# A change to a kernel

A Trainium2 kernel in raw Bass. Each change is traced through the code before it is run; then its result is given, and at the end why.

## The inputs

From the reference program:

~~~python
D_MODEL = 1024
BATCH = 1
SEQ = 512
DEPTH = 1
D_MIX = D_MODEL
D_A = D_MIX // 2
D_B = D_MIX - D_A
CHUNK = 128
H_A = 4
HD_A = D_A // H_A
H_B = 4
HD_B = D_B // H_B
CONV_W = 31
D_FF = 4 * D_MODEL
IN_COLS = 2 * D_A + 2 * D_B
EPS = 1e-6
HEAD_DIM = 64
DSA_HEADS = 8
DIFF_HEADS = 4
DIFF_DIM = 64
IDX_HEADS = 8
IDX_DIM = 64
TOPK_MAX = 256
D_FF_2 = 4 * D_MODEL
ROPE_THETA = 10000.0
Q_BLOCK = 128
NEG = -1e30
DSA_W = DSA_HEADS * HEAD_DIM
DIFF_W = DIFF_HEADS * 2 * DIFF_DIM
MIX_W = DSA_W + DIFF_W
IN_SIZES = (DSA_W, DSA_W, DSA_W,
            IDX_HEADS * IDX_DIM, IDX_DIM, IDX_HEADS,
            DIFF_W, DIFF_W, DIFF_W)
IN_COLS_2 = int(sum(IN_SIZES))
SPLIT_POINTS = tuple(int(v) for v in np.cumsum(IN_SIZES)[:-1])
f32 = jnp.float32
_drawn_inputs = setup_inputs
def setup_inputs(seed=0):
    out = dict(first_inputs(seed))
    for name, value in second_inputs(seed + 1).items():
        if name != "x":
            out[name + "_2"] = value
    return out
def setup_inputs(seed=0):
    import zlib
    import numpy as np
    out = dict(_drawn_inputs(seed))
    spreads = {}
    factors = {'sgu_ln_g': 9.54,
     'sgu_ln_b': 23.607,
     'conv_ln_b': 3.391,
     'g_post_mix_2': 3.989,
     'g_pre_mlp_2': 12.617,
     'g_post_mlp_2': 45.136,
     'g_diff_sub_2': 12.129,
     'lambda_q1_2': 43.528,
     'lambda_k1_2': 200.0,
     'lambda_q2_2': 2.781,
     'sgu_b': 3.059}
    for name, (base, spread) in spreads.items():
        noise = np.random.default_rng([zlib.crc32(name.encode()), seed]).standard_normal(out[name].shape)
        drawn = base * np.exp(spread * noise) if base else spread * noise
        out[name] = __import__('jax').numpy.asarray(drawn.astype(out[name].dtype))
    for name, factor in factors.items():
        out[name] = (out[name] * factor).astype(out[name].dtype)
    return out
~~~

## The kernel

This version passes the check below. Parts that the changes do not touch are left out, as marked.

~~~python
from contextlib import ExitStack
import math
import numpy as np
import concourse.bass as bass
from concourse import mybir
F32 = mybir.dt.float32
F32R = mybir.dt.float32r
ALU = mybir.AluOpType
ACT = mybir.ActivationFunctionType
P = 128
D = 1024
S = 512
KT = D // P
TB = S // P
FF = 4 * D
FT = FF // P
FH = FT // 2
# ... lines 18 to 30 left out
SLOTS = 4
WARM_MIDDLE = 3
POOL_TILES = 2
C_GLU = 0
# ... lines 35 to 38 left out
C_IDXK = C_FF1 + 4 * FH
C_QI = C_IDXK + 1
# ... lines 41 to 46 left out
C_FF2 = C_OUT2 + 8
CHUNKS = C_FF2 + 4 * FH
# ... lines 49 to 56 left out
DIFF_TILES = DIFF_HEADS * TB
PAIRS = HEADS // 2
TILES = DIFF_TILES + PAIRS * TB
SPREAD_AT = {14: 0, 15: 1, 19: 2, 20: 3}
# ... lines 61 to 98 left out
def build(nc, a):
    ctx = ExitStack()
    with ctx:
# ... lines 102 to 113 left out
        xh = sb("xh", [P, KT, S], F32R)
        xl = sb("xl", [P, KT, S], F32R)
        raw = [sb(f"raw{i}", [P, 1024]) for i in range(SLOTS)]
        wh = [sb(f"wh{i}", [P, 1024], F32R) for i in range(SLOTS)]
        wl = [sb(f"wl{i}", [P, 1024], F32R) for i in range(SLOTS)]
        uh_at = place[0]
        uh = sb("uh", [P, FH, S], F32R)
        ul_at = place[0]
        ul = sb("ul", [P, FH, S], F32R)
        ident = sb("ident", [P, P])
        ones = sb("ones", [P, P])
        center = sb("center", [P, P])
        mask = sb("mask", [P, S])
        inv = sb("inv", [P, 2])
        eps = sb("eps", [P, TB])
        cols = sb("cols", [P, NCOLS])
        rb = sb("rb", [P, S])
        ss = sb("ss", [P, S])
        sq = [sb(f"sq{i}", [P, S]) for i in range(2)]
        sd = sb("sd", [P, 8])
# ... lines 134 to 138 left out
        ss2 = tmp[2]
# ... lines 140 to 183 left out
        bank = [ctx.enter_context(nc.psum_tensor(f"bank{i}", [P, S], F32)) for i in range(8)]
        NB = bank[7]
# ... lines 186 to 198 left out
        sums_done, sd_ready, rn_ready, bc_done, bc_used = (
            sem("sums_done"), sem("sd_ready"), sem("rn_ready"), sem("bc_done"), sem("bc_used"))
        xh_ready, xl_ready, sq_ready, sq_added = sem("xh_ready"), sem("xl_ready"), sem("sq_ready"), sem("sq_added")
# ... lines 202 to 212 left out
        mixa_high, mixa_low, mixb_high, mixb_low = (
            sem("mixa_high"), sem("mixa_low"), sem("mixb_high"), sem("mixb_low"))
# ... lines 215 to 228 left out
        ym_gained, y_scaled, y_gained, x4_ready, x4_kept = (
            sem("ym_gained"), sem("y_scaled"), sem("y_gained"), sem("x4_ready"), sem("x4_kept"))
# ... lines 231 to 282 left out
        def _(pool):
            nc.gpsimd.memset(ident[:], 0.0).then_inc(consts_ready, 1)
            nc.gpsimd.memset(mask[:], 0.0).then_inc(consts_ready, 1)
# ... lines 286 to 293 left out
            nc.gpsimd.memset(ones[:], 1.0).then_inc(consts_ready, 1)
            nc.gpsimd.memset(inv[:, 0:1], 1.0 / D).then_inc(consts_ready, 1)
            nc.gpsimd.memset(inv[:, 1:2], 1.0 / P).then_inc(consts_ready, 1)
            nc.gpsimd.memset(eps[:], EPS).then_inc(consts_ready, 1)
            nc.gpsimd.memset(gpad[:, :, 0:PAD], 0.0).then_inc(consts_ready, 1)
            def high(c):
                nc.gpsimd.tensor_scalar(wh[c][:], raw[c][:], 1.0, 1.0, ALU.mult, ALU.mult).then_inc(high_ready, 1)
# ... lines 301 to 304 left out
            for i in range(2):
# ... lines 306 to 312 left out
                nc.gpsimd.tensor_tensor(wl[0][:, half_chunk], raw[0][:, half_chunk], wh[0][:, half_chunk].bitcast(F32),
# ... lines 314 to 322 left out
            def split_rounds(first, last):
                with pool.Fori(first, last) as i:
                    for c in range(SLOTS):
                        pool.wait_ge(raw_loaded[c], i * 16 + 16)
                        pool.wait_ge(chunk_done, i * SLOTS + (c - SLOTS + 1))
                        pool.sem_inc(slot_open, 1)
                        high(c)
                        pool.wait_ge(high_ready, i * SLOTS + (c + 1))
                        low(c)
            def split_chunk(n):
                pool.wait_ge(raw_loaded[n % SLOTS], 16 * (n // SLOTS + 1))
                pool.wait_ge(chunk_done, n - SLOTS + 1)
                high(n % SLOTS)
                pool.wait_ge(high_ready, n + 1)
                low(n % SLOTS)
            def head_low2(h):
                pool.wait_ge(xh_ready, 3 * KT + h + 1)
                nc.gpsimd.tensor_tensor(xl[:, 4 + h], kept[h][:], xh[:, 4 + h].bitcast(F32), ALU.subtract
                                        ).then_inc(xl_ready, 1)
# ... lines 342 to 345 left out
            def head_low(h):
                pool.wait_ge(mixb_high, h + 1)
                nc.gpsimd.tensor_tensor(ul[:, 4 + h], tmb[2 + h % 2][:], uh[:, 4 + h].bitcast(F32), ALU.subtract
                                        ).then_inc(mixb_low, 1)
            pool_taps = [0]
            def conv_taps(n):
                for t in range(pool_taps[0], pool_taps[0] + n):
                    src, w = gpad[:, 3, t:t + S], col("conv_w", 3 * TAPS + t)
                    out = ss if t else conv_p
# ... lines 355 to 357 left out
                        pool.wait_ge(conv_pool, t)
                    nc.gpsimd.tensor_scalar(out[:], src, w, None, ALU.mult).then_inc(conv_pool if t == 0 else tap_ready, 1)
                    if t:
                        pool.wait_ge(tap_ready, t)
# ... lines 362 to 367 stand in the diff
                    nc.gpsimd.tensor_tensor(vg[:, t], vg[:, t], rows[:, ROW_LNB:ROW_LNB + S], ALU.add
                                            ).then_inc(v_done, 1)
            after_chunk = {C_GLU + 7: (lambda: glu(1),), C_V + 1: (lambda: glu(2),), C_U: (lambda: glu(3),),
                           C_U + 2: (lambda: head_low(0),), C_U + 3: (lambda: conv_taps(2),),
# ... lines 372 to 376 left out
            for n in range(SLOTS, C_FF1):
                split_chunk(n)
                for job in after_chunk.get(n, ()):
                    job()
            last_round = (C_OUT2 + 3) // SLOTS
            split_rounds(C_FF1 // SLOTS, last_round)
            for n in range(last_round * SLOTS, last_round * SLOTS + SLOTS):
                split_chunk(n)
# ... lines 385 to 392 stand in the diff
            for j in range(POOL_TILES):
                k = KT - POOL_TILES + j
                nc.gpsimd.tensor_tensor(y[:, k], y[:, k], rb[:], ALU.mult).then_inc(pool_result, 1)
                pool.wait_ge(pool_result, 2 * j + 1)
                nc.gpsimd.tensor_tensor(x[:, k], x[:, k], y[:, k], ALU.add).then_inc(pool_result, 1)
        @block.tensor
        def _(pe):
            mm = nc.tensor.matmul
            def three(out, wh_, wl_, mh, ml, start, stop):
                mm(out, wh_, mh, start=start, stop=False)
                mm(out, wh_, ml, start=False, stop=False)
                return mm(out, wl_, mh, start=False, stop=stop)
            def chunk_transposed(s, out, mh, ml, operand=None, tiles0=0, start=True, stop=True, hooks={}):
                for k in range(8):
                    if operand is not None:
                        pe.wait_ge(operand[0], operand[1] + k + 1)
                    ks = slice(k * P, k * P + P)
                    last = three(out, wh[s][:, ks], wl[s][:, ks], mh[:, tiles0 + k], ml[:, tiles0 + k],
                                 start and k == 0, stop and k == 7)
                    if k in hooks:
                        hooks[k]()
                last.then_inc(chunk_done, 1)
            def group_natural(n0, b0, before, between=()):
                for j in range(4):
                    s = (n0 + j) % SLOTS
                    pe.wait_ge(split_ready, n0 + j + 1)
                    for t in range(TB):
                        out = bank[(b0 + t) % 4][:]
                        ts = slice(t * P, t * P + P)
                        if j == 0:
                            pe.wait_ge(evacuated, before + t + 1)
                        for kk in range(2):
                            k = 2 * j + kk
                            ws = slice(kk * 512, kk * 512 + 512)
                            mm(out, xh[:, k, ts], wh[s][:, ws], start=k == 0, stop=False)
                            mm(out, xh[:, k, ts], wl[s][:, ws], start=False, stop=False)
                            last = mm(out, xl[:, k, ts], wh[s][:, ws], start=False, stop=k == 7)
# ... lines 430 to 434 left out
            def several(n0, banks, tiles0, between=None, evacuated_before=None, lag=0):
                for turn in range(8 + lag * (len(banks) - 1)):
                    for c, b in enumerate(banks):
                        k = turn - lag * c
                        if not 0 <= k < 8:
                            continue
                        s = (n0 + c) % SLOTS
                        ks = slice(k * P, k * P + P)
                        pe.wait_ge(xh_ready, tiles0 + k + 1)
                        if n0 + c == 0 and k == 0:
                            pe.wait_ge(half_split, 1)
                        if k == (4 if n0 + c == 0 else 0):
                            pe.wait_ge(split_ready, n0 + c + 1)
                        if k == 0 and evacuated_before is not None:
                            pe.wait_ge(evacuated, evacuated_before + c + 1)
                        mm(bank[b][:], wh[s][:, ks], xh[:, k], start=k == 0, stop=False)
                        mm(bank[b][:], wl[s][:, ks], xh[:, k], start=False, stop=False)
                    for c, b in enumerate(banks):
                        k = turn - lag * c
                        if not 0 <= k < 8:
                            continue
                        s = (n0 + c) % SLOTS
                        pe.wait_ge(xl_ready, tiles0 + k + 1)
                        last = mm(bank[b][:], wh[s][:, k * P:k * P + P], xl[:, k], start=False, stop=k == 7)
                        if k == 7:
                            last.then_inc(chunk_done, 1)
                    if between is not None:
                        between(turn)
            def norm_sums(i, src, which, ready, count, src2=None):
                if i >= 1:
                    pe.wait_ge(bc_used, i)
                pe.wait_ge(ready, count)
                for t in range(TB):
                    last = mm(NB[:, t:t + 1], src[:, t * P:t * P + P], inv[:, which:which + 1],
                              start=True, stop=True)
                if src2 is not None:
                    for t in range(TB):
                        last = mm(NB[:, 4 + t:5 + t], src2[:, t * P:t * P + P], inv[:, which:which + 1],
                                  start=True, stop=True)
                last.then_inc(sums_done, 1)
            def head_sums(h):
                at = 4 * (h % 2)
                if h == 0:
                    pe.wait_ge(bc_used, 8)
                elif h == 2:
                    pe.wait_ge(bc_used, 10)
                pe.wait_ge(head_sq, 5 + h)
                pe.wait_ge(eps_scaled, h + 1)
                mm(NB[:, at:at + TB], ident[:], scaled_eps[:, TB * h:TB * h + TB], start=True, stop=False)
                for t in range(TB):
                    last = mm(NB[:, at + t:at + t + 1], sq[h % 2][:, t * P:t * P + P], inv[:, 1:2],
                              start=False, stop=t == TB - 1)
# ... lines 487 to 501 stand in the diff
                    last = mm(out[:, t * P:t * P + P], r[:, t:t + 1].to_broadcast([P, P]), ident[:],
                              start=True, stop=True)
                return last
            def norm_spread(i):
                pe.wait_ge(rn_ready, i + 1)
                r = rn1[:] if i == 6 else rn[:, 4:8] if i in (9, 11) else rn[:, 0:4]
                spread(NB, r).then_inc(bc_done, 1)
            def conv_center(h):
# ... lines 510 to 512 left out
                mm(bank[4][:], center[:], conv_a[:, h % 2], start=True, stop=False)
                if h == 3:
                    pe.wait_ge(conv_pool, POOL_TAPS)
                    mm(bank[4][:], center[:], conv_p[:], start=False, stop=False)
                mm(bank[4][:], center[:], conv_o[:, h % 2], start=False, stop=True).then_inc(centered, 1)
            def mix_tokens(h):
# ... lines 519 to 522 left out
                pe.wait_ge(evacuated, E_U + h + 1)
                out = bank[h]
                bias = rows[:, ROW_BS + h * P:ROW_BS + h * P + P].unsqueeze(1).to_broadcast([P, TB, P])
                mm(out[:].rearrange("p (a b) -> p a b", a=TB), ident[:], bias, start=True, stop=False)
                for c in range(TB):
# ... lines 528 to 538 stand in the diff
            chunk_transposed(3, bank[3][:], xh, xl, hooks={1: lambda: norm_spread(0)})
            for n in range(C_GLU + 4, C_V):
                pe.wait_ge(split_ready, n + 1)
                pe.wait_ge(evacuated, n - 3)
                chunk_transposed(n % SLOTS, bank[n % 4][:], xh, xl)
            group_natural(C_V, 0, E_V - 4, between=(lambda: conv_center(0), lambda: norm_sums(1, sq[0], 1, head_sq, 1),
                                                    lambda: norm_spread(1)))
            for m in range(4):
# ... lines 547 to 549 left out
                chunk_transposed(n % SLOTS, bank[m][:], xh, xl)
                if m == 1:
                    conv_center(1)
                if m == 2:
                    norm_sums(2, sq[1], 1, head_sq, 2)
            norm_spread(2)
            for h in range(4):
                mix_tokens(h)
            def out1_first(o):
                n = C_OUT1 + o // 2
                if o % 2 == 0:
                    pe.wait_ge(split_ready, n + 1)
                if o < 4:
                    pe.wait_ge(mixa_low, o + 1)
# ... lines 564 to 573 stand in the diff
                    c, i = divmod(3 * o + k, 8)
                    n = C_OUT1 + 4 + c
                    pe.wait_ge(split_ready, n + 1)
                    if k == 0:
                        pe.wait_ge(evacuated, E_OUT1 + o + 5)
                    pe.wait_ge(mixb_low, k + 1)
                    ws = slice(i * P, i * P + P)
                    last = three(bank[o % 4][:], wh[n % SLOTS][:, ws], wl[n % SLOTS][:, ws],
                                 uh[:, 4 + k], ul[:, 4 + k], k == 0, k == 2)
# ... lines 583 to 586 left out
            def out1_last(o):
# ... lines 588 to 593 left out
                if o >= 4:
                    pe.wait_ge(xl_ready, KT + o - 3)
                ws = slice(o * P, o * P + P)
                last = three(bank[X1_BANKS[o % 4]][:], wh[n % SLOTS][:, ws], wl[n % SLOTS][:, ws], uh[:, 7], ul[:, 7],
                             True, True)
                last.then_inc(chunk_done if o == 7 else part_done, 1)
            for o in range(8):
# ... lines 601 to 603 left out
                if o == 6:
                    norm_sums(3, sq[0], 1, head_sq, 3)
                if o == 7:
                    norm_spread(3)
# ... lines 608 to 612 left out
            norm_sums(4, sq[1], 1, head_sq, 4)
            out1_heads(4, range(3))
            norm_spread(4)
# ... lines 616 to 619 left out
            def feed_forward(c0, e0, down0, xl0, ul0, i, squares, together, between=None):
                for h in range(2):
                    up0 = c0 + 2 * FH * h
                    first = 0
                    if h == 0:
                        first = 1
                        several(up0, range(together), xl0, between, evacuated_before=e0 - 4)
                        sums_at, spread_at = (0, 2) if i == 5 else (2, 4)
                        norms = {sums_at: lambda: norm_sums(i, ss, 0, sq_added, squares),
                                 spread_at: lambda: norm_spread(i)}
                        for c in range(together, 4):
                            pe.wait_ge(split_ready, up0 + c + 1)
                            pe.wait_ge(evacuated, e0 + c - 3)
                            if c == 3 and i == 5:
                                pe.wait_ge(xl_ready, xl0 + KT)
                            chunk_transposed((up0 + c) % SLOTS, bank[c][:], xh, xl,
                                             hooks=norms if c == together else {})
                    with pe.Fori(first, FH // 4) as r:
                        for c in range(4):
                            pe.wait_ge(split_ready, r * 4 + (up0 + c + 1))
                            pe.wait_ge(evacuated, r * 4 + (e0 + h * FH + c - 3))
                            chunk_transposed((up0 + c) % SLOTS, bank[c][:], xh, xl)
                    dn0 = up0 + FH
                    for c in range(4):
# ... lines 644 to 647 left out
                        chunk_transposed((dn0 + c) % SLOTS, bank[4 + o][:], uh, ul, tiles0=8 * kk,
                                         operand=(ul_ready, ul0 + h * FH + 8 * kk) if o == 0 else None,
                                         start=kk == 0, stop=kk == 1)
                    with pe.Fori(1, 4) as r:
                        for c in range(4):
                            o, kk = divmod(c, 2)
                            pe.wait_ge(split_ready, r * 4 + (dn0 + c + 1))
                            if kk == 0:
                                pe.wait_ge(down_out, r * 2 + (down0 + 8 * h + o - 1))
# ... lines 657 to 666 stand in the diff
                    N = (tb + 1) * P
                    if i in (0, 4):
                        pe.wait_ge(rope_moved[i // 4], 16 * 8)
                    if i == 0:
# ... lines 671 to 673 left out
                        pe.wait_ge(bc_used, 8)
                    if i >= 4:
                        pe.wait_ge(relu_out, i - 3)
                    r = slice(64 * (h % 2), 64 * (h % 2) + 64)
# ... lines 678 to 685 stand in the diff
            norm_spread(7)
            project(C_QI + 2, 3)
            pe.wait_ge(evacuated, E_P2 + 1)
            for t in range(TB):
                last = nc.tensor.transpose(bank[6][:, t * 32:t * 32 + 32], tmp[3][64:96, t * P:t * P + P],
                                           ident[64:96, 64:96])
            last.then_inc(wi_transposed, 1)
            project(C_QI + 3, 4)
            project(C_QD, 5)
            for m in range(1, 7):
                project(C_QD + m, 5 + m)
                logits(4 * (m - 1))
            project(C_KD + 3, 12)
            group_natural(C_VD, 1, E_P2 + 9)
            group_natural(C_VA, 1, E_VD)
            def scores(n):
# ... lines 702 to 711 left out
                for e in range(2):
                    if n:
                        pe.wait_ge(shifted, 2 * n + e - 1)
                    r = slice(64 * e, 64 * e + 64)
                    mm(bank[4 + e][:, 0:N], q[r, h, tb * P:tb * P + P], k[r, h, 0:N],
                       start=True, stop=True).then_inc(scores_done, 1)
            def turn(n):
                diff, h, tb = tile_of(n)
                for e in turns_of(n):
# ... lines 721 to 726 left out
                    for j in range(tb + 1):
                        last = nc.tensor.transpose(out[:, j * P:j * P + P], probs[2 * (n % 3) + e][:, j * P:j * P + P],
                                                   ident[:])
                    last.then_inc(turned, 1)
            def values(n):
                diff, h, tb = tile_of(n)
                t = slice(tb * P, tb * P + P)
# ... lines 734 to 739 left out
                else:
# ... lines 741 to 743 left out
                    elif tb == 0:
                        pe.wait_ge(xl_ready, 3 * KT + 4 + h - 1)
                pe.wait_ge(pT_ready, turns_to(n))
                for j in range(tb + 1):
                    b = slice(j * P, j * P + P)
                    if diff:
                        last = mm(out, vd[:, j, h * P:h * P + P], pT[n % 2][0][:, b], start=j == 0, stop=j == tb)
                        continue
                    for e in range(2):
                        c = (2 * h + e) * HD
                        last = mm(out[64 * e:64 * e + 64], va[:, j, c:c + HD], pT[n % 2][e][:, b],
                                  start=j == 0, stop=j == tb)
                last.then_inc(pv_done, 1)
            def out2_part(o, k, slot, out):
                pe.wait_ge(xl_ready, 3 * KT + (k + 4) % 8 + 1)
                ws = slice(k % 4 * 256 + o % 2 * P, k % 4 * 256 + o % 2 * P + P)
                return three(out[:], wh[slot][:, ws], wl[slot][:, ws], xh[:, k], xl[:, k], k % 4 == 0, k % 4 == 3)
            def out2_piece(piece):
                o, k = divmod(piece, 4)
                n = C_OUT2 + o // 2
                if k == 0:
# ... lines 765 to 768 left out
                    if o == 1:
                        pe.wait_ge(xl_ready, 3 * KT + DIFF_HEADS)
# ... lines 771 to 775 left out
            def project_part(c, k0, k1):
# ... lines 777 to 780 left out
                for k in range(k0, k1):
                    ks = slice(k * P, k * P + P)
                    last = three(out[:], wh[slot][:, ks], wl[slot][:, ks], xh[:, k], xl[:, k], k == 0, k == 7)
                if k1 == 8:
                    last.then_inc(chunk_done, 1)
# ... lines 786 to 808 stand in the diff
                n = C_OUT2 + 4 + m
                pe.wait_ge(split_ready, n + 1)
                if m == 0 and ks[0] == 0:
                    pe.wait_ge(xl_ready, 3 * KT + 4 + 3)
# ... lines 813 to 822 left out
            out2(1, range(3))
            out2(0, range(3, 4))
            out2(1, range(3, 4))
            out2(2, range(4))
# ... lines 827 to 838 stand in the diff
        def _(act):
            A = nc.scalar.activation
            act.dma_start(cols[:], a["cols"]).then_inc(cols_loaded, 16)
            act.wait_ge(consts_ready, 11)
            A(soft[:, 0:1], eps[:, 0:1], ACT.Sqrt).then_inc(table_loaded, 1)
            def norm_sd(i):
                act.wait_ge(sums_done, i + 1 if i < 7 else i)
# ... lines 846 to 852 stand in the diff
            squares = [0]
            def square(src, scale=1.0):
                i = squares[0]
                if i >= 2:
                    act.wait_ge(sq_added, i - 1)
                A(sq[i % 2][:], src, ACT.Square, scale=scale).then_inc(sq_ready, 1)
                squares[0] += 1
            act.wait_ge(cols_loaded, 16)
            act.wait_ge(consts_ready, 11)
            for k in range(KT):
                act.wait_ge(x_loaded[k], 16)
                A(xh[:, k], x[:, k], ACT.Copy, scale=col("norm1", k)).then_inc(xh_ready, 1)
                if k >= 2:
                    act.wait_ge(xl_ready, k - 1)
                A(xg_bank[k % 2][:], x[:, k], ACT.Copy, scale=col("norm1", k)).then_inc(xg_ready, 1)
            for k in range(KT):
                if k >= 2:
                    act.wait_ge(sq_added, k - 1)
                A(sq_bank[k % 2][:], x[:, k], ACT.Square).then_inc(sq_ready, 1)
            squares[0] += KT
# ... lines 873 to 879 left out
            def head_in(h):
                act.wait_ge(centered, h + 1)
                if h >= 2:
                    act.wait_ge(bc_used, h)
                    act.wait_ge(sums_done, h)
                A(sq[h % 2][:], bank[4][:], ACT.Square).then_inc(head_sq, 1)
                A(cm[:, h % 2], bank[4][:], ACT.Copy).then_inc(cm_ready, 1)
            def head_out(h):
                act.wait_ge(bc_used, h + 2)
# ... lines 889 to 896 left out
                A(uh[:, 4 + h], out[:], ACT.Copy).then_inc(mixb_high, 1)
# ... lines 898 to 906 left out
            def a_high(h):
                act.wait_ge(mix_used, h + 1)
                A(uh[:, h], bank[h][:], ACT.Copy).then_inc(mixa_high, 1)
# ... lines 910 to 917 left out
            A(mvs[:, :, 2:3], mvs[:, :, 1:2], ACT.Sqrt, bias=eps[:, 0:1]).then_inc(v_std, 1)
# ... lines 919 to 930 left out
            A(soft[:, 0:1], eps[:, 0:1], ACT.Sqrt).then_inc(table_loaded, 1)
# ... lines 932 to 934 left out
            A(soft[:, 0:1], eps[:, 0:1], ACT.Sqrt).then_inc(table_loaded, 1)
# ... lines 936 to 938 left out
            A(soft[:, 0:1], eps[:, 0:1], ACT.Sqrt).then_inc(table_loaded, 1)
            for k in range(KT):
                act.wait_ge(x1_ready, k + 1)
                A(xh[:, k], x1_bank[k % 4][:], ACT.Copy, scale=col("norm2", k)).then_inc(xh_ready, 1)
# ... lines 943 to 961 left out
            for k in range(KT):
                act.wait_ge(down_out, 8 + k + 1)
                A(xh[:, k], x[:, k], ACT.Copy, scale=fgp[:, k:k + 1]).then_inc(xh_ready, 1)
# ... lines 965 to 968 left out
            A(sd[:, 4:8], rn[:, 4:8], ACT.Sqrt, bias=eps[:, 0:1]).then_inc(sd_ready, 1)
# ... lines 970 to 988 left out
            def relu(i0):
                for i in range(i0, i0 + 4):
# ... lines 991 to 994 left out
                    else:
                        act.wait_ge(sq_added, 4 * KT)
# ... lines 997 to 1025 left out
            def keep_turned(n):
                diff, h, tb = tile_of(n)
                N = (tb + 1) * P
                if n >= 2:
                    act.wait_ge(pv_done, n - 1)
                else:
                    act.wait_ge(score_step, 24)
                if n == DIFF_TILES:
                    act.wait_ge(pv_done, DIFF_TILES)
                for e in turns_of(n):
                    act.wait_ge(turned, turns_to(n - 1) + e + 1)
                    A(pT[n % 2][e][:, 0:N], bank[turn_bank[e]][:, 0:N], ACT.Copy).then_inc(pT_ready, 1)
            def keep_output(h):
# ... lines 1039 to 1044 left out
                A(kept[h][:], bank[1 if h == 3 else 6][:], ACT.Copy).then_inc(o_kept, 1)
                act.wait_ge(o_kept, h + 1)
                A(sq[h % 2][:], kept[h][:], ACT.Square).then_inc(head_sq, 1)
            def head_roots(n):
# ... lines 1049 to 1058 stand in the diff
                    act.wait_ge(bc_used, 9 + h)
                    A(xh[:, 4 + h], kept[h][:] if h < 2 else NB[:], ACT.Copy).then_inc(xh_ready, 1)
                if n + 2 < TILES:
                    exp(n + 2)
# ... lines 1063 to 1072 left out
                if n == 16:
                    A(soft[:, 31:32], eps[:, 0:1], ACT.Sqrt).then_inc(table_loaded, 1)
                if n == 9:
                    head_roots(n)
                if n > DIFF_TILES + TB and n % TB == 1 or n == TILES:
                    pair = (n - DIFF_TILES - 1) // TB - (n != TILES)
                    act.wait_ge(pv_done, DIFF_TILES + TB * (pair + 1))
                    A(xh[:, pair], bank[(6, 1)[pair % 2]][:], ACT.Copy).then_inc(xh_ready, 1)
            for n in range(-2, TILES + 1):
                step(n)
            A(soft[:, 0:1], eps[:, 0:1], ACT.Sqrt).then_inc(table_loaded, 1)
            for k in range(KT):
# ... lines 1085 to 1087 left out
                square(ym[:, k])
# ... lines 1089 to 1091 left out
            def keep_x4(k):
                act.wait_ge(xl_ready, 4 * KT + k + 1)
                A(x[:, k], x4_bank[k % 3][:], ACT.Copy).then_inc(x4_kept, 1)
            for k in range(KT):
                act.wait_ge(x4_ready, k + 1)
# ... lines 1097 to 1106 stand in the diff
            for k in range(KT):
                act.wait_ge(down_out, 24 + k + 1)
                square(y[:, k])
                if k < KT - 1:
# ... lines 1111 to 1114 left out
            A(rb[:], bank[6][:], ACT.Copy).then_inc(bc_used, 1)
        @block.vector
        def _(dve):
# ... lines 1118 to 1125 left out
            squares = [0]
            lows = [0]
            def add_square(acc, first, out=None):
                i = squares[0]
                dve.wait_ge(sq_ready, i + 1)
                if first:
                    V.tensor_copy(acc[:], sq[i % 2][:]).then_inc(sq_added, 1)
                else:
                    dve.wait_ge(sq_added, i)
                    V.tensor_tensor((acc if out is None else out)[:], acc[:], sq[i % 2][:], ALU.add).then_inc(sq_added, 1)
                squares[0] += 1
            def low_part(k, src, gain):
                dve.wait_ge(xh_ready, lows[0] + 1)
                V.scalar_tensor_tensor(out=xl[:, k], in0=src, scalar=gain, in1=xh[:, k].bitcast(F32),
                                       op0=ALU.mult, op1=ALU.subtract).then_inc(xl_ready, 1)
                lows[0] += 1
            def low_of(k, src):
                dve.wait_ge(xh_ready, lows[0] + 1)
                V.tensor_tensor(xl[:, k], src, xh[:, k].bitcast(F32), ALU.subtract).then_inc(xl_ready, 1)
                lows[0] += 1
            def norm_factor(i, keep=None):
                dve.wait_ge(sd_ready, i + 1 if i < 8 else i - 1)
                if i:
                    dve.wait_ge(bc_done, i)
                V.reciprocal(rn[:, 0:TB], sd[:, 0:TB]).then_inc(rn_ready, 1)
# ... lines 1151 to 1155 left out
            for k in range(KT):
                dve.wait_ge(xh_ready, k + 1)
                dve.wait_ge(xg_ready, k + 1)
                V.tensor_tensor(xl[:, k], xg_bank[k % 2][:], xh[:, k].bitcast(F32), ALU.subtract).then_inc(xl_ready, 1)
            lows[0] += KT
            for k in range(KT):
                dve.wait_ge(sq_ready, k + 1)
                if k == 0:
                    V.tensor_copy(ss[:], sq_bank[0][:]).then_inc(sq_added, 1)
                else:
                    dve.wait_ge(sq_added, k)
                    V.tensor_tensor(ss[:], sq_bank[k % 2][:], ss[:], ALU.add).then_inc(sq_added, 1)
            squares[0] += KT
            norm_factor(0, keep=rn1)
            dve.wait_ge(bc_used, 1)
            def value(j):
                dve.wait_ge(chunk_done, C_GLU + 2 * j + 1)
                mul(gpad[:, j, PAD:], bank[(2 * j) % 4][:], rb[:]).then_inc(evacuated, 1)
            def gate(j):
                dve.wait_ge(chunk_done, C_GLU + 2 * j + 2)
# ... lines 1176 to 1211 left out
            def head_scale(h):
# ... lines 1213 to 1215 left out
                mul(tmp[2 + h % 2][:], cm[:, h % 2], NB[:]).then_inc(bc_used, 1)
# ... lines 1217 to 1237 left out
            def gated_low(h):
                dve.wait_ge(mixa_high, h + 1)
                V.tensor_tensor(ul[:, h], bank[h][:], uh[:, h].bitcast(F32), ALU.subtract).then_inc(mixa_low, 1)
            def out1_first(k):
# ... lines 1242 to 1245 left out
                V.tensor_tensor(x[:, k], bank[k % 4][:], x[:, k], ALU.add).then_inc(evacuated, 1)
            def out1_heads(k):
# ... lines 1248 to 1254 left out
                V.tensor_tensor(x[:, k], bank[k % 4][:], x[:, k], ALU.add).then_inc(evacuated, 1)
            def out1_last(k):
# ... lines 1257 to 1263 left out
                V.tensor_tensor(out, out, x[:, k], ALU.add).then_inc(x1_ready, 1)
# ... lines 1265 to 1345 left out
            def x1_square(k):
                i = squares[0]
                dve.wait_ge(sq_ready, i + 1)
                if k == 0:
                    V.tensor_copy(NB[:], sq[i % 2][:]).then_inc(sq_added, 1)
                else:
                    dve.wait_ge(sq_added, i)
                    V.tensor_tensor(NB[:] if k < KT - 1 else ss[:], sq[i % 2][:], NB[:], ALU.add).then_inc(sq_added, 1)
# ... lines 1354 to 1362 left out
            dve.wait_ge(bc_used, 6)
# ... lines 1364 to 1375 left out
            def down_loop(dn0, acc, add):
                with dve.Fori(0, 4) as r:
                    for o in range(2):
                        dve.wait_ge(chunk_done, r * 4 + (dn0 + 2 * o + 2))
                        dst = acc[:, bass.ds(r * 2 + o, 1), :].rearrange("p a n -> p (a n)")
                        if add:
                            V.tensor_tensor(dst, bank[4 + o][:], dst, ALU.add).then_inc(down_out, 1)
                        else:
                            V.tensor_copy(dst, bank[4 + o][:]).then_inc(down_out, 1)
            def down_tile(k, dn0, acc, done0):
                dve.wait_ge(chunk_done, dn0 + 2 * k + 2)
                dve.wait_ge(down_out, done0)
                V.tensor_tensor(acc[:, k], bank[4 + k % 2][:], acc[:, k], ALU.add).then_inc(down_out, 1)
# ... lines 1389 to 1408 left out
            dve.wait_ge(sd_ready, 7)
# ... lines 1410 to 1413 left out
            dve.wait_ge(sd_ready, 8)
            link(V.reciprocal(stats[:, 1, 0:4], sd[:, 4:8]))
            mul(rn1[:], stats[:, 1, 0:4], rn[:, 0:4]).then_inc(rn_ready, 2)
            dve.wait_ge(bc_used, 7)
# ... lines 1418 to 1429 left out
            V.tensor_tensor(tmb[1][0:32, :], tmp[0][0:32, :], tmp[1][0:32, :], ALU.add).then_inc(ki_ready, 1)
# ... lines 1431 to 1444 left out
            def rope_join(g, out0):
# ... lines 1446 to 1451 left out
                V.tensor_tensor(ropey[:, g % 2, 1], tmp[2][:], tmb[3][:], ALU.add).then_inc(rope_ready, 1)
# ... lines 1453 to 1494 left out
            def x3_scale(k):
                if k == 0:
                    dve.wait_ge(bc_used, 8)
# ... lines 1498 to 1529 left out
            def normalise(n):
# ... lines 1531 to 1537 left out
                if diff:
# ... lines 1539 to 1542 left out
                    V.scalar_tensor_tensor(out=p, in0=probs[slot + 1][:, 0:N], scalar=soft[:, f + 1:f + 2],
                                           in1=p, op0=ALU.mult, op1=ALU.add).then_inc(probs_ready, 1)
# ... lines 1545 to 1554 left out
            def step(n):
                if n in LOW_AT:
                    h = LOW_AT[n]
                    if h == 2:
                        dve.wait_ge(xl_ready, 3 * KT + 2)
                        lows[0] += 2
                    dve.wait_ge(xh_ready, lows[0] + 1)
                    V.tensor_tensor(xl[:, 4 + h], NB[:], xh[:, 4 + h].bitcast(F32), ALU.subtract).then_inc(xl_ready, 1)
                    lows[0] += 1
                if 0 <= n < TILES:
                    normalise(n)
                if n + 2 < TILES:
                    shift(n + 2)
                if n in (12, 18):
                    b = n // 18
                    dve.wait_ge(sd_ready, 9 + b)
                    dve.wait_ge(bc_done, 8 + 2 * b)
                    V.reciprocal(rn[:, 0:8], sd[:, 0:8]).then_inc(rn_ready, 2)
                if n in SPREAD_AT:
                    h = SPREAD_AT[n]
                    dve.wait_ge(bc_done, 9 + h)
                    V.scalar_tensor_tensor(out=kept[h][:] if h < 2 else NB[:], in0=kept[h][:], scalar=diff_gain[:],
                                           in1=NB[:], op0=ALU.mult, op1=ALU.mult).then_inc(bc_used, 1)
# ... lines 1578 to 1586 left out
            for n in range(-2, TILES + 1):
# ... lines 1588 to 1604 left out
            for k in range(KT):
                if k % 2:
                    dve.wait_ge(chunk_done, C_OUT2 + 4 + k // 2 + 1)
                else:
# ... lines 1609 to 1618 stand in the diff
                if k >= 3:
                    dve.wait_ge(x4_kept, k - 2)
                dve.wait_ge(ym_gained, k + 1)
                mul(x4_bank[k % 3][:], ym[:, k], NB[:]).then_inc(y_scaled if k < KT - 1 else bc_used, 1)
            def x4_sum(k):
                dve.wait_ge(x3_ready, k + 1)
                out = x4_bank[k % 3][:]
                if k < KT - 1:
                    dve.wait_ge(y_scaled, k + 1)
                else:
                    dve.wait_ge(bc_used, 13)
# ... lines 1630 to 1646 stand in the diff
            for k in range(KT):
                x4_low(k)
                if k < KT - 1:
# ... lines 1650 to 1657 stand in the diff
            down_loop(C_FF2 + FH, y, False)
            hidden(1, E_FF2, 2 * FH, C_FF2 + 2 * FH)
            for k in range(KT):
# ... lines 1661 to 1666 stand in the diff
            def scale_result(k):
                mul(bank[k][:], y[:, k], NB[:]).then_inc(scaled_result, 1)
            def add_result(k):
                dve.wait_ge(scaled_result, k + 1)
                V.tensor_tensor(x[:, k], bank[k][:], x[:, k], ALU.add).then_inc(result, 1)
# ... lines 1672 to 1736 left out
~~~

## The check

Each version is built for the chip and then run in the instruction-level simulator with its race detector on. The run must end, and the outputs must be finite and agree with the reference within bounds. A version can fail by a data race, a semaphore race, a deadlock, NaN or inf, wrong values, a read of memory that it has not written, or a refusal by the build. The simulator fills memory that was never written with NaN and refuses most reads of bytes that still belong to an earlier tile.

## Change 1, to the kernel above

~~~diff
--- before.py
+++ after.py
@@ -362,6 +362,14 @@
                         pool.wait_ge(conv_pool, t)
                         nc.gpsimd.tensor_tensor(conv_p[:], conv_p[:], ss[:], ALU.add).then_inc(conv_pool, 1)
                 pool_taps[0] += n
+            def x4_squares():
+                done = 5 * KT
+                pool.wait_ge(sq_ready, done + 2)
+                nc.gpsimd.tensor_tensor(ss[:], sq[0][:], sq[1][:], ALU.add).then_inc(sq_added, 2)
+                for k in range(2, KT):
+                    pool.wait_ge(sq_ready, done + k + 1)
+                    pool.wait_ge(sq_added, done + k)
+                    nc.gpsimd.tensor_tensor(ss[:], ss[:], sq[k % 2][:], ALU.add).then_inc(sq_added, 1)
             def v_shift():
                 for t in range(TB):
                     pool.wait_ge(v_gained, t + 1)
@@ -385,8 +393,13 @@
                 if n == C_OUT2 + 3:
                     head_low2(0)
                     head_low2(1)
-            split_rounds(last_round + 1, C_FF2 // SLOTS + 1)
-            split_rounds(C_FF2 // SLOTS + 1, CHUNKS // SLOTS)
+            split_rounds(last_round + 1, (C_FF2 + 3) // SLOTS)
+            second_round = (C_FF2 + 3) // SLOTS
+            for n in range(second_round * SLOTS, second_round * SLOTS + SLOTS):
+                split_chunk(n)
+                if n == C_FF2 + 3:
+                    x4_squares()
+            split_rounds(second_round + 1, CHUNKS // SLOTS)
             for n in range(CHUNKS // SLOTS * SLOTS, CHUNKS):
                 split_chunk(n)
             pool.wait_ge(bc_used, 15)
@@ -487,15 +500,14 @@
                 last.then_inc(sums_done, 1)
             def norm_sums_last(i, count):
                 pe.wait_ge(bc_used, i)
-                mm(NB[:, 0:TB], ident[:], eps[:], start=True, stop=False)
-                pe.wait_ge(sq_added, count - 2)
+                mm(NB[:], ident[:], eps[:, 0:1].to_broadcast([P, S]), start=True, stop=False)
+                mean = inv[:, 0:1].to_broadcast([P, P])
+                pe.wait_ge(sq_added, count - 1)
                 for t in range(TB):
-                    mm(NB[:, t:t + 1], ss[:, t * P:t * P + P], inv[:, 0:1], start=False, stop=False)
-                for i in range(2):
-                    pe.wait_ge(sq_ready, count - 1 + i)
-                    for t in range(TB):
-                        last = mm(NB[:, t:t + 1], sq[i][:, t * P:t * P + P], inv[:, 0:1], start=False,
-                                  stop=i == 1 and t == TB - 1)
+                    mm(NB[:, t * P:t * P + P], ss[:, t * P:t * P + P], mean, start=False, stop=False)
+                pe.wait_ge(sq_ready, count)
+                for t in range(TB):
+                    last = mm(NB[:, t * P:t * P + P], sq[1][:, t * P:t * P + P], mean, start=False, stop=t == TB - 1)
                 last.then_inc(sums_done, 1)
             def spread(out, r):
                 for t in range(TB):
@@ -528,11 +540,11 @@
                     last = mm(out[:, c * P:c * P + P], vg[:, c, h * P:h * P + P], sguw[:, h],
                               start=False, stop=c == TB - 1)
                 last.then_inc(mixed, 1)
-            def keep_warm(turns, n=S):
+            def keep_warm(turns):
                 for _ in range(turns):
-                    mm(bank[0][:, 0:n], ones[:], mask[:, 0:n], start=True, stop=True)
+                    mm(bank[0][:], ones[:], mask[:], start=True, stop=True)
             pe.wait_ge(consts_ready, 11)
-            several(C_GLU, (0, 1), 0, lag=2)
+            several(C_GLU, (0, 1), 0, lag=4)
             pe.wait_ge(split_ready, 3)
             chunk_transposed(2, bank[2][:], xh, xl, hooks={4: lambda: norm_sums(0, ss, 0, sq_added, KT)})
             pe.wait_ge(split_ready, 4)
@@ -564,10 +576,14 @@
                 else:
                     pe.wait_ge(evacuated, E_OUT1 + o - 3)
                 for k in range(4):
+                    pe.wait_ge(mixa_high, k + 1)
+                    ws = slice(k * 256 + o % 2 * P, k * 256 + o % 2 * P + P)
+                    mm(bank[o % 4][:], wh[n % SLOTS][:, ws], uh[:, k], start=k == 0, stop=False)
+                    mm(bank[o % 4][:], wl[n % SLOTS][:, ws], uh[:, k], start=False, stop=False)
+                for k in range(4):
                     pe.wait_ge(mixa_low, k + 1)
                     ws = slice(k * 256 + o % 2 * P, k * 256 + o % 2 * P + P)
-                    last = three(bank[o % 4][:], wh[n % SLOTS][:, ws], wl[n % SLOTS][:, ws], uh[:, k], ul[:, k],
-                                 k == 0, k == 3)
+                    last = mm(bank[o % 4][:], wh[n % SLOTS][:, ws], ul[:, k], start=False, stop=k == 3)
                 last.then_inc(chunk_done if o % 2 else first_even_done, 1)
             def out1_heads(o, ks):
                 for k in ks:
@@ -657,10 +673,10 @@
                             chunk_transposed((dn0 + c) % SLOTS, bank[4 + o][:], uh, ul, tiles0=8 * kk,
                                              start=kk == 0, stop=kk == 1)
             feed_forward(C_FF1, E_FF1, 0, KT, 0, 5, 2 * KT, 3, lambda turn: out1_last(4 + turn) if turn < 4 else None)
-            def project(n, u, operand=None):
+            def project(n, u, operand=None, hooks={}):
                 pe.wait_ge(split_ready, n + 1)
                 pe.wait_ge(evacuated, E_P2 + u - 3)
-                chunk_transposed(n % SLOTS, bank[u % 4][:], xh, xl, operand=operand)
+                chunk_transposed(n % SLOTS, bank[u % 4][:], xh, xl, operand=operand, hooks=hooks)
             def logits(i0):
                 for i in range(i0, i0 + 4):
                     tb, h = 1 + i // HEADS, i % HEADS
@@ -678,8 +694,7 @@
                     mm(bank[4 + i % 4][:, 0:N], qi[r, h // 2, tb * P:tb * P + P], ki[r, 0:N],
                        start=True, stop=True).then_inc(logit_done, 1)
             project(C_IDXK, 0, operand=(xl_ready, 2 * KT))
-            norm_sums(6, ss, 0, sq_added, 4 * KT, src2=ss2)
-            project(C_QI, 1)
+            project(C_QI, 1, hooks={0: lambda: norm_sums(6, ss, 0, sq_added, 4 * KT, src2=ss2)})
             norm_spread(6)
             project(C_QI + 1, 2)
             pe.wait_ge(bc_used, 7)
@@ -786,23 +801,25 @@
             def step(n):
                 if n + 2 < TILES:
                     scores(n + 2)
-                if n in SPREAD_AT:
+                if n in SPREAD_AT and SPREAD_AT[n] < 3:
                     h = SPREAD_AT[n]
-                    pe.wait_ge(*((xl_ready, 3 * KT + 3) if h == 3 else (bc_used, 8 + h)))
+                    pe.wait_ge(bc_used, 8 + h)
                     norm_spread(8 + h)
                 if n < 17:
                     project_part(*part_at(n))
                 for piece in pieces_at(n):
                     out2_piece(piece)
-                if n == 17:
-                    head_sums(2)
-                    head_sums(3)
                 if 0 <= n < TILES:
                     turn(n)
+                if n in SPREAD_AT and SPREAD_AT[n] == 3:
+                    pe.wait_ge(xl_ready, 3 * KT + 3)
+                    norm_spread(11)
                 if n >= 1:
                     values(n - 1)
                 if n in (5, 9):
                     head_sums(n // 4 - 1)
+                if n in (16, 17):
+                    head_sums(n - 14)
             for n in range(-2, TILES + 1):
                 step(n)
             def out2(m, ks):
@@ -827,12 +844,10 @@
             out2(3, range(4))
             pe.wait_ge(evacuated, E_OUT2 + 8 + 5)
             norm_sums_last(12, 5 * KT)
-            keep_warm(1, S // 2)
             norm_spread(12)
             keep_warm(WARM_MIDDLE)
             feed_forward(C_FF2, E_FF2, 16, 4 * KT, 2 * FH, 13, 6 * KT, 3)
             norm_sums_last(14, 7 * KT)
-            keep_warm(1, S // 2)
             norm_spread(14)
             spread(bank[6], rn[:, 0:4]).then_inc(last_spread, 1)
         @block.scalar
@@ -846,7 +861,7 @@
                 A(sd[:, 0:TB], NB[:, 0:TB], ACT.Sqrt, bias=eps[:, 0:1]).then_inc(sd_ready, 1)
             def norm_sd_last(i):
                 act.wait_ge(sums_done, i)
-                A(sd[:, 0:TB], NB[:, 0:TB], ACT.Sqrt).then_inc(sd_ready, 1)
+                A(sd[:, 0:TB], NB[:].rearrange("p (a b) -> p a b", a=TB)[:, :, 0], ACT.Sqrt).then_inc(sd_ready, 1)
             def norm_rb(i, out):
                 act.wait_ge(bc_done, i + 1)
                 A(out[:], NB[:], ACT.Copy).then_inc(bc_used, 1)
@@ -1049,10 +1064,10 @@
                 act.wait_ge(sums_done, n // 8 * 2 + 7)
                 A(sd[:, 0:8], NB[:, 0:8], ACT.Sqrt).then_inc(sd_ready, 1)
             def step(n):
+                if 0 <= n < TILES:
+                    keep_turned(n)
                 if n == 17:
                     head_roots(n)
-                if 0 <= n < TILES:
-                    keep_turned(n)
                 if n in HIGH_AT:
                     h = HIGH_AT[n]
                     act.wait_ge(chunk_done, C_OUT2)
@@ -1097,10 +1112,12 @@
                 A(xh[:, k], x4_bank[k % 3][:], ACT.Copy, scale=col("pre_mlp", k)).then_inc(xh_ready, 1)
                 if k:
                     keep_x4(k - 1)
+                if k >= 2:
+                    square(x[:, k - 2])
+            square(x[:, KT - 2])
             keep_x4(KT - 1)
-            for k in range(KT):
-                act.wait_ge(x4_kept, k + 1)
-                square(x[:, k])
+            act.wait_ge(x4_kept, KT)
+            square(x[:, KT - 1])
             norm_sd(13)
             norm_rb(13, rb)
             hidden(E_FF2, 2 * FH)
@@ -1609,10 +1626,12 @@
                     dve.wait_ge(even_out_done, 4 + k // 2 + 1)
                 V.tensor_tensor(ym[:, k], bank[OUT2_BANKS[k % 4]][:], ym[:, k], ALU.add).then_inc(evacuated, 1)
                 if 0 < k < KT - 1:
-                    add_square(bank[4], k == 1, ss if k == KT - 2 else None)
+                    add_square(bank[4], k == 1)
+                if k == KT - 2:
+                    add_square(bank[4], False, ss)
             norm_factor(12)
-            dve.sem_inc(sq_added, 2)
-            squares[0] += 2
+            dve.sem_inc(sq_added, 1)
+            squares[0] += 1
             def x4_scale(k):
                 if k == 0:
                     dve.wait_ge(bc_done, 13)
@@ -1630,17 +1649,6 @@
                 V.tensor_tensor(out, out, x[:, k], ALU.add).then_inc(x4_ready, 1)
             def x4_low(k):
                 low_part(k, x4_bank[k % 3][:], col("pre_mlp", k))
-            def x4_square(k):
-                i = squares[0]
-                dve.wait_ge(sq_ready, i + 1)
-                if k == 0:
-                    dve.wait_ge(x4_kept, KT - 2)
-                    V.tensor_copy(bank[6][:], sq[i % 2][:]).then_inc(sq_added, 1)
-                else:
-                    dve.wait_ge(sq_added, i)
-                    V.tensor_tensor(bank[6][:] if k < KT - 1 else ss[:], sq[i % 2][:], bank[6][:], ALU.add
-                                    ).then_inc(sq_added, 1)
-                squares[0] += 1
             x4_scale(0)
             x4_sum(0)
             x4_scale(1)
@@ -1650,8 +1658,7 @@
                     x4_sum(k + 1)
                 if k < KT - 2:
                     x4_scale(k + 2)
-            for k in range(KT):
-                x4_square(k)
+            squares[0] += KT
             norm_factor(13)
             dve.wait_ge(bc_used, 14)
             hidden(0, E_FF2, 2 * FH, C_FF2)
@@ -1661,6 +1668,8 @@
                 down_tile(k, C_FF2 + 3 * FH, y, 24)
                 if 0 < k < KT - 1:
                     add_square(ss, k == 1)
+                if k == KT - 2:
+                    add_square(ss, False)
             norm_factor(14)
             dve.wait_ge(bc_done, 15)
             dve.wait_ge(y_gained, KT)
~~~

### Trace

1. Hunks in order.
   - Pool: new `x4_squares` (`sq`, `ss`, `sq_ready`, `sq_added`); `second_round` uses `split_chunk` in place of a Fori.
   - `norm_sums_last`: all 512 columns of `NB` (bank 7), broadcast operands, one direct read of `sq[1]`.
   - `keep_warm` loses `n`; the first `several` gets lag 4.
   - `out1_first` splits high and low terms, with new `mixa_high` waits.
   - `project` takes hooks; `norm_sums(6)` moves into chunk `C_QI`.
   - PE `step`: `head_sums(2)`, `head_sums(3)` and `norm_spread(11)` move. ACT `step`: `keep_turned` goes ahead of `head_roots`.
   - `norm_sd_last` reads a strided view of `NB`.
   - ACT x4 loop: squares are interleaved, and the `x4_kept` wait stays only for the last tile.
   - DVE: the ym and y chains gain one add; `x4_square` is removed; `squares[0]` is adjusted.

2. Count `sq_added` with KT = 8. Does the ym chain meet `count - 1`? For k = 1..6 `add_square(bank[4], k == 1)` runs six times, and k = 6 adds `add_square(bank[4], False, ss)`, giving seven adds and 32 + 7 = 39. `norm_sums_last(12, 5 * KT)` waits for 39, then `sq_ready` 40. Index 39 is odd, so `sq[1]` is the right buffer. `dve.sem_inc(sq_added, 1)` makes 40, and follows `norm_factor(12)`, whose `sd_ready` wait lies downstream of those sums. The increment therefore cannot overtake the adds.

3. Pool chain, `done = 40`. The first add waits for `sq_ready` 42, adds `sq[0]` and `sq[1]` into `ss`, and adds 2, giving 42. k = 2 waits for `sq_ready` 43 and `sq_added` 42, giving 43. k = 7 waits for 48 and 47, giving 48. `norm_sums(13, ss, ..., 6 * KT)` waits for 48. On the ACT side, index 41 overwrites `sq[1]` after `sq_added` 40, which comes after PE read the old contents; index 42 waits for 41, met only by the jump to 42. The buffers are protected. SBUF operands on GpSimd are legal, and each in-place add waits for its predecessor, as the Trainium skill demands between Pool instructions.

4. Can Pool block PE? The call stands after `split_chunk(C_FF2 + 3)`, so the four chunks that PE needs up to the `norms` hook are split already. Later chunks in `second_round` wait only on `chunk_done`. No cycle shows. `split_chunk` does not increment `slot_open`; its waiters, if any, are in left-out lines, and no verdict is taken from them.

5. y chain: `squares[0] += KT` puts DVE at 48. Seven adds reach 55, and `norm_sums_last(14, 7 * KT)` waits for 55 and `sq_ready` 56. The first copy into `ss` follows `norm_factor(13)`, after PE's read. Consistent.

6. `norm_sums_last` on PE. The start matmul writes eps over 512 columns, exactly one bank, and sets every bit; the eight following matmuls have `start=False` and accumulate. `ss` slice transposed times `[P, P]` of 1/D gives the mean in all 128 columns of block t. The view `[:, :, 0]` picks columns 0, 128, 256, 384, giving `[P, 4]` to match `sd[:, 0:TB]`. Step-0 moving operands already occur in `mix_tokens`. Are the old `NB` readers finished? For 12, PE has waited for `xl_ready` up to 3·KT + 8 in `out2_part`, so the last `NB` subtraction is done; for 14, `bc_used` 14 is the `norm_rb(13)` copy. Closed.

7. The ACT x4 loop. Trip k prints: wait `x4_ready` k + 1; `A(xh[:, k], ...)`; `keep_x4(k - 1)`; `square(x[:, k - 2])`. The square reads `x[:, k - 2]`, which `keep_x4(k - 2)` wrote on the same engine with `A(x[:, k], x4_bank[k % 3][:], ACT.Copy).then_inc(x4_kept, 1)`. The removed loop had `act.wait_ge(x4_kept, k + 1)` before each square. Does any remaining wait imply that write's completion, that is `x4_kept >= k - 1`?

8. First trip, k = 2: `x[:, 0]`, needing `x4_kept` 1. Waits passed since `keep_x4(0)`: `x4_ready` 3, `xl_ready` 4·KT + 2, and `sq_added` 39 inside `square` (index 40). On DVE, `x4_scale(2)` has no `x4_kept` wait because `if k >= 3` is false; `x4_sum(2)` and `low_part(1)` wait on `x3_ready`, `y_scaled` and `xh_ready`. None of these follows the completion of `keep_x4(0)`. `x4_scale(3)`, which does wait for `x4_kept` 1, is issued after `x4_sum(2)` and `low_part(1)`.

9. Middle trip, k = 5: `x[:, 3]`, needing 4. `x4_ready` 6 implies `x4_scale(5)`, which waited for `x4_kept` 3, covering tiles 0..2 only. `low_part(4)` follows that same scale, so it gives 3 as well. `sq_added` 42 for index 43 covers the squares of tiles 0 and 1. One short. After the loop `square(x[:, KT - 2])` needs 7: `x4_scale(7)` gives 5, and `sq_added` 45 covers squares of tiles 0..4. Only one square lies between writer and reader. Only tile 7 has its wait, `act.wait_ge(x4_kept, KT)`.

10. Does ACT's queue close it? The Trainium skill calls the ScalarE queue strict FIFO, which is issue order. The Bass rules ask for same-engine waits because pipelines are deep, and the VectorE page says a same-engine read after write is not made safe by the drain. Its remark that one intervening DVE op removed the staleness is a measurement on VectorE, not an ordering edge. The surrounding code waits at a distance too: `x4_sum` waits on `y_scaled` with other operations between, and `add_result` on `scaled_result`. So in the cases traced in steps 8 and 9 the write of the tile and the square's read have nothing to order them.

11. Remaining places.
   - `out1_first`: the `mixa_high` waits cover `uh`, and the kept `mixa_low` and `evacuated` waits cover bank reuse and `ul`; sums are unchanged.
   - lag 4: 12 turns, k in range for both banks, waits intact.
   - `norm_sums(6)` still waits for 4·KT.
   - `head_sums(2)` at 16 needs `bc_used` 10, which DVE step 15 supplies; `head_sums(3)` follows `turn(17)`, so `keep_turned(17)` before `head_roots(17)` makes no cycle.
   - `norm_spread(11)` follows `turn(20)`, and DVE runs `normalise(20)` before its `SPREAD_AT` wait. No cycle there.
   - The dropped `x4_kept, KT - 2` wait guarded bank 6 scratch that is gone; bank reuse by the down projection follows `norm_sums(13)`, downstream of `x4_kept` 8.

12. Weighing. The counts, the PSUM rewrite and the moved PE steps hold. The fault is that the squares of x4 tiles 0..6 lost their `x4_kept` waits, with the surviving chain reaching at least one tile too few in the cases traced. Values would probably be right in simulated order, so the race detector should be what stops it: a data race on `x` between `keep_x4` and `square` on ACT. The doubt is whether the detector counts in-order execution on one engine as an order.

Verdict before the run: it fails with a data race (chance of passing: 30 in 100).

### Result

The version failed with a data race.

~~~text
RaceCondition: Single-core race (core 0)
READ(x_49) without proper synchronization with prior op WRITE(x_49) which is Activation instruction #440, but this READ is only synchronized with Activation instructions through #439.
Prior Instruction I-6031 : ACT Activation wait:S[xl_ready]>=33 out=[dt.float32@x_49_set:[[4096, 128], [1, 512]]] in=[dt.float32@bank4_set:[[512, 128], [1, 512]], 0, 1, 0] func=ActivationFunctionType.Copy  update:S[x4_kept]++1
Current Instruction I-6037 : ACT Activation wait:S[sq_added]>=39 out=[dt.float32@sq0_75_set:[[512, 128], [1, 512]]] in=[dt.float32@x_49_set:[[4096, 128], [1, 512]], 0, 1, 0] func=ActivationFunctionType.Square  update:S[sq_ready]++1
~~~

## Trying a fix

Steps 7 to 9 found this: I-6031, waiting for `xl_ready` 33, is `keep_x4(0)` (#440), and I-6037, waiting for `sq_added` 39, is `square(x[:, 0])`, ordered only through #439. A repair supplies `x4_kept` k - 1 in the loop and KT - 1 behind it.

~~~diff
--- before.py
+++ after.py
@@ -1114,5 +1114,7 @@
                     keep_x4(k - 1)
                 if k >= 2:
+                    act.wait_ge(x4_kept, k - 1)
                     square(x[:, k - 2])
+            act.wait_ge(x4_kept, KT - 1)
             square(x[:, KT - 2])
             keep_x4(KT - 1)
~~~

Tile k - 2 is written by increment k - 1 of `x4_kept`, so every square now follows its write. Each wait names an increment already issued on ACT, so it adds no cycle; the later `keep_x4` increment follows the counted ones, as in the removed loop. The remaining risk lies past the old stop: the Pool chain on `sq_added`, and `second_round` without `slot_open` increments, whose waiters, if any, are not printed. The printed counts close, which favours a pass. Chance of passing: 79 in 100.

The patched version passed the check.

The pass confirms that the `x4_kept` waits were the fault the check met, and it clears the Pool chain and `second_round` in the simulator; the patched version was not run on a chip. The patch cures the fault: each count is exactly that of the tile's writer. It keeps the squares interleaved and gives up only the freedom to read a tile before its copy ends. No run tested the other hunks alone.

## Why change 1 failed

The rule, from the message and the Bass rules: a read must be ordered after the write's completion, on the same engine too, and queue order is not enough. Before the change, `act.wait_ge(x4_kept, k + 1)` before each square gave that order.

Harm on a chip is unclear. The Trainium skill measures stale same-engine reads mainly between consecutive VectorE ops and says one intervening DVE op removed them. Here two ACT instructions intervene in the reported pair, and one for tile 6.

The trace in hindsight. Steps 7 to 9 decided it, and they hold. For tile 6 step 9 counts 5 from the `x4_kept` waits; it would be 6 if `sq_added` 45 is taken to cover every ACT instruction through the square of tile 4, which is issued after `keep_x4(5)`. Either count is short of 7. One detail of step 4 is false: `split_chunk` waits on `raw_loaded` and `high_ready` too, not only on `chunk_done`; the patched version's pass shows no deadlock from it. Step 3 also stretches a rule: the demand for a wait that it cites concerns a Pool instruction that reads partitions a different Q7 core wrote, while in the adds on `ss` each core reads back its own partitions. The general rule on same-engine waits is what these waits serve. Step 10's remark on the distance between `scaled_result` and `add_result` rests on left-out call lines. The result settles step 12's doubt: the detector does not accept ACT's issue order as an order. Step 12's guess that the failing version's values would be right was not tested. The patched version's pass agrees with steps 2 to 6 and 11 in the simulator, apart from those two details.

To carry over. When a loop of reads is interleaved with the same engine's writes, check for each trip, and for the read left after the loop, that some wait implies that tile's write has completed, counting what other engines' semaphores really guarantee.
